# Neighbourhood attention block with gated projections, residual and RMS normalisation

A Trainium2 kernel in Tile, and a series of changes to it. Each change is traced through the code, then its result is given.

The kernel normalises 2048 rows, projects them to queries, keys, values and gates, and stages the results in DRAM. `stage_one` and `stage_two` compute value tiles with `values_of` and other projections with `seven_products`, a seven-product scheme in which each F32 operand is split into a high and a low F32R tile and summed in PSUM banks. The main loop then takes head pairs and row blocks: `scores`, an exponential with the row extreme as bias, `normalise` and `values`, with remaining projections and output rows fed in between. Pools with fixed slot counts (`wp`, `raw`, `sp`, `ev`, eight PSUM `bank` slots and others) bound what is live. Recorded tile accesses order the engines, and the `later` list decides where delayed stores and loads enter the code.

## The inputs

The reference program's inputs, by name, type and shape:

~~~text
x: float32 [1, 2048, 1024]
norm_0: float32 [1024]
w_in_0: float32 [1024, 4096]
rpb_0: float32 [16, 15, 31]
w_out_0: float32 [1024, 1024]
norm_1: float32 [1024]
w_in_1: float32 [1024, 10240]
w_out_1: float32 [1024, 1024]
norm_f: float32 [1024]
~~~

## The kernel

This version passes the check below. Parts that the changes do not touch are left out, as marked.

~~~python
from contextlib import ExitStack
import numpy as np
import concourse.bass as bass
import concourse.tile as tile
from concourse import mybir
from concourse._compat import with_exitstack
from concourse.masks import make_identity
F32 = mybir.dt.float32
F32R = mybir.dt.float32r
BF16 = mybir.dt.bfloat16
I32 = mybir.dt.int32
AF = mybir.ActivationFunctionType
OP = mybir.AluOpType
PSUM = bass.MemoryType.PSUM
DRAM = bass.MemoryType.DRAM
S, D, H, HD = 2048, 1024, 16, 64
ROWS, GW, KH, KW = 32, 64, 8, 16
NK = D // 128
NU = 4 * D // 256
NP = H // 2
RPB_ROWS, RPB_W = 26, 32
EPS = 1e-6
ROOT = (0.703952253, 2.38924456)
ROOT_K = 2 * (2 * ROOT[0]) ** 2
NF_SCALE = -2 * ROOT[0] * 0.375 * ROOT_K ** 2
NEG = -1e30
RES_BUFS, RES_EARLY = 3, 1
KEY_ROWS = [(0, 11), (4, 19), (12, 27), (20, 32)]
KEY_COLS = [(0, 24), (8, 40), (24, 56), (40, 64)]
ROW_TYPE = [0, 1, 1, 2]
COL_TYPE = [0, 1, 1, 2]
TYPE_ROWS = [(0, 11), (-4, 11), (-4, 8)]
TYPE_COLS = [(0, 24), (-8, 24), (-8, 16)]
MASK_N = [[(u1 - u0) * (v1 - v0) for v0, v1 in TYPE_COLS] for u0, u1 in TYPE_ROWS]
MASK_ALL = sum(sum(n) for n in MASK_N[:2])
LAST_ALL = sum(MASK_N[2])
KINDS = {"q": 0, "k": 4, "v": 8, "g": 12}
def mask_table():
    out = []
    for t, (u0, u1) in enumerate(TYPE_ROWS):
        T = (0, 1, 3)[t]
        for c, (v0, v1) in enumerate(TYPE_COLS):
            C = (0, 1, 3)[c]
# ... lines 44 to 58 left out
def build(ctx, tc, x, xr, xt, wg, rpb, last, w_out, n0, nf, masks, out):
    nc = tc.nc
    ctx.enter_context(tc.manual_schedule())
    dram = ctx.enter_context(tc.tile_pool(name="dram", bufs=1, space=DRAM))
    qd = [dram.tile([128, S], F32, name=f"qd{p}") for p in range(NP)]
    kd = [dram.tile([128, S], F32, name=f"kd{p}") for p in range(NP)]
    sgd = [dram.tile([128, S], F32, name=f"sgd{p}") for p in range(NP)]
    vd = [dram.tile([4, S, 128], F32, name=f"vd{u}") for u in range(2)]
    ogd = [dram.tile([128, 4, NP, 128], F32, name=f"ogd{T}") for T in range(4)]
    def pool(name, bufs):
        p = ctx.enter_context(tc.tile_pool(name=name, bufs=bufs))
        return lambda shape, dt, nm: p.tile(shape, dt, name=nm, tag=name)
    one = ctx.enter_context(tc.tile_pool(name="one", bufs=1))
    xs = pool("xs", 32)
    wp = pool("wp", 8)
    raw = pool("raw", 6)
    kp = pool("kp", 2)
    qp = pool("qp", 2)
    vp = pool("vp", 2)
    vhalf = []
    def vh(shape, dt, nm):
        if not vhalf:
            t = vp([128, 1024], dt, nm)
            vhalf.extend((t[:, :512], t[:, 512:]))
        return vhalf.pop(0)
    sp = pool("sp", 2)
    xp = pool("xp", 8)
    mkp = pool("mkp", 1)
    pt = pool("pt", 1)
    mp = pool("mp", 10)
    ep = pool("ep", 2)
    def sixths():
        t = pt([128, 3072], F32R, "sixths")
        return [t[:, i * 512:i * 512 + 512] for i in range(6)]
    lp = pool("lp", 1)
    ev = pool("ev", 8)
    rbp = pool("rbp", 3)
    tiny = ctx.enter_context(tc.tile_pool(name="tiny", bufs=6))
    banks = ctx.enter_context(tc.tile_pool(name="banks", bufs=8, space=PSUM))
    def bank(n, name):
        return banks.tile([128, n], F32, name=name, tag="bank")
    z = ev([128, 512], BF16, "z")
    nc.vector.memset(z, 0.0)
    zp = bank(512, "zp")
    for _ in range(8):
        nc.tensor.matmul(zp, z[:, :128], z, start=True, stop=True)
    ident = one.tile([128, 128], F32, name="ident")
    make_identity(nc, ident)
    ones = one.tile([128, 128], F32, name="ones")
    nc.vector.memset(ones, 1.0)
    onesr = one.tile([128, 128], F32R, name="onesr")
    rt = one.tile([128, 16], F32, name="rt")
    rth = one.tile([128, 8], F32, name="rth")
    g0 = one.tile([128, NK], F32, name="g0")
    accs = [one.tile([128, 512], F32, name=f"acc{i}") for i in range(2)]
    nc.scalar.dma_start(g0, n0)
    def rsqrt(y, m, n):
        h = tiny.tile([128, 8], I32, name="h")[:, :n]
        a = tiny.tile([128, 8], F32, name="a")[:, :n]
        nc.vector.tensor_scalar(h, m.bitcast(I32), 1, None, op0=OP.arith_shift_right)
        nc.vector.tensor_scalar(y.bitcast(I32), h, -1, 0x5F3759DF, op0=OP.mult, op1=OP.add)
        for _ in range(3):
            nc.vector.tensor_tensor(a, y, y, OP.mult)
            nc.vector.scalar_tensor_tensor(a, a, -0.5, m, op0=OP.mult, op1=OP.mult)
            nc.vector.scalar_tensor_tensor(y, a, 1.5, y, op0=OP.add, op1=OP.mult)
    MK = []
    def load_masks():
        MK.append(mkp([128, MASK_ALL], BF16, "mk"))
        nc.sync.dma_start(MK[0], masks)
# ... lines 128 to 169 left out
    def square(t, half, tile_):
        c = t // 4
        if c not in rows:
            rows[c] = tiny.tile([128, 8], F32, name="ss")
        i = 2 * (t % 4) + half
        nc.scalar.activation(tile_, tile_, AF.Square, accum_out=rows[c][:, i:i + 1])
    def stats(c):
        ss = rows.pop(c)
        m = tiny.tile([128, 8], F32, name="m")[:, :4]
# ... lines 179 to 184 left out
    def diagonal(c):
        dg = ev([128, 512], F32, "dg")
        for i in range(4):
            nc.vector.tensor_scalar(dg[:, i * 128:(i + 1) * 128], ident, rt[:, 4 * c + i:4 * c + i + 1], None,
                                    op0=OP.mult)
        dgs[c] = h, l = ev([128, 512], F32R, "dgh"), ev([128, 512], F32R, "dgl")
        nc.scalar.activation(h, dg, AF.Copy)
        nc.vector.tensor_tensor(l, dg, h.bitcast(F32), OP.subtract)
    def spread_rstd(c):
        p = bank(512, "prb")
        h, l = dgs.pop(c)
        nc.tensor.matmul(p, onesr, h, start=True, stop=False)
        nc.tensor.matmul(p, onesr, l, start=False, stop=True)
        rb[c] = rbp([128, 512], F32, "rb")
        if c < 2:
            nc.scalar.activation(lay("k", rb[c]), of("k", p), AF.Copy)
        else:
            nc.scalar.activation(rb[c], p, AF.Copy)
# ... lines 203 to 207 left out
    def units(k, j):
        return [KINDS[k] + j + i for i in range(2 if k == "v" else 1)]
# ... lines 210 to 226 left out
    AHEAD = 5
    clock = [0.0]
    runs = [0]
    def now():
        return clock[0] + 26 * runs[0]
# ... lines 232 to 237 left out
            def tiles_(a, b):
                return (a[0] // 2 * 2, a[1], b) if KINDS["v"] <= a[0] < KINDS["g"] else (*a, b)
# ... lines 240 to 251 left out
    def consume(n, asked=False, turn=False):
        for _ in range(n):
            load_ahead()
            if attending[0] and not asked and not turn:
                return
            if state["used"] == len(items) or not may_use(items[state["used"]]):
                return
            if attending[0] and now() - asked_at[items[state["used"]]] < 36 and not asked:
                return
            it = items[state["used"]]
            state["used"] += 1
            use_item(it)
# ... lines 264 to 268 left out
    def of(kind, t):
        return t.rearrange("p (r c s) -> p r s c", c=8, s=8) if kind == "k" else t.rearrange("p (n s) -> p s n", s=8)
    def lay(kind, t):
        return t.rearrange("p (r s c) -> p r s c", s=8, c=8) if kind == "k" else t.rearrange("p (s n) -> p s n", s=8)
    later = []
    def store(key, lag, f):
        n = len(later)
        while n and later[n - 1][0] > clock[0] + lag:
            n -= 1
        later.insert(n, (clock[0] + lag, key, f))
    def due(n):
        clock[0] += n
        while later and later[0][0] <= clock[0]:
            later.pop(0)[2]()
    written = set()
    def must(*keys):
        assert all(k in written for k in keys), keys
        for n in range(len(later) - 1, -1, -1):
            if later[n][1] in keys:
                for _ in range(n + 1):
                    later.pop(0)[2]()
                break
# ... lines 291 to 294 left out
    def give(kind, hp, c, t, bank_=False):
        while sum(e[1][0] in "kqg" for e in later) > 1:
            later.pop(0)[2]()
        s = slice(c * 512, c * 512 + 512)
        written.add((kind, hp, c))
        to, at = (lambda o: lay(kind, o), of(kind, t)) if bank_ else (lambda o: o, t)
        if kind == "g":
            sg = ev([128, 512], F32, "sg")
            nc.scalar.activation(to(sg), at, AF.Tanh, scale=0.5)
            nc.vector.scalar_tensor_tensor(to(sg), to(sg), 1.0, at, op0=OP.add, op1=OP.mult)
            store(("g", hp, c), 12, lambda: nc.sync.dma_start(sgd[hp][:, s], sg))
            return
        if bank_:
            t = ev([128, 512], F32, kind)
            nc.scalar.activation(to(t), at, AF.Copy, scale=HD ** -0.5 if kind == "q" else 1.0)
        elif kind == "q":
            nc.scalar.activation(t, t, AF.Copy, scale=HD ** -0.5)
        store((kind, hp, c), 12, lambda: nc.sync.dma_start((qd if kind == "q" else kd)[hp][:, s], t))
    def group(w, a, c, n):
        p = bank(512, "pp")
        for k in range(NK):
            if k in (1, 4, 7):
                consume(1)
            b = 2 * a + k // 4
            cols = slice(k % 4 * 128, k % 4 * 128 + 128)
            need(("w", w, b))
            need(("x", k, c))
            nc.tensor.matmul(p, wh[w, b][:, cols], hh[k, c], start=(k == 0), stop=False)
            yield 1
            nc.tensor.matmul(p, wh[w, b][:, cols], hl[k, c], start=False, stop=False)
            yield 1
            nc.tensor.matmul(p, wl[w, b][:, cols], hh[k, c], start=False, stop=(k == NK - 1))
            if k % 4 == 3 and n == last_use["w", w]:
                freed.add((*w, b))
            yield 1
        return p
    def evac_v(u, t, p):
        v = ev([128, 512], F32, "v")
        nc.scalar.activation(v, p, AF.Copy, scale=rth[:, t:t + 1] if t < 8 else 0.5)
        dst = vd[u].rearrange("h n d -> n h d")[t * 128:t * 128 + 128]
        written.add(("v", u, t))
        store(("v", u, t), 8, lambda: nc.sync.dma_start(dst, v.rearrange("p (h d) -> p h d", h=4)))
    order7 = (1, 6, 2, 7, 5, 4, 3)
    uses = {1: ("A11", "B11"), 2: ("A12", "B21"), 3: ("S4", "B22"), 4: ("A22", "T4"),
            5: ("S1", "T1"), 6: ("S2", "T2"), 7: ("S3", "T3")}
    quarter = {"A11": 0, "A12": 1, "A21": 2, "A22": 3}
    def seven_products(us, c0, X1, also):
        seq = [(n, P) for n in range(len(us)) for P in order7]
        last = len(us) - 1
        A, F, B, U = {}, {}, {}, {}
        made = [0]
        def load_w(n, f):
            A[n, f] = raw([128, 512], F32, "raw")
            k, j = us[n]
            b = 512 * quarter[f]
            nc.sync.dma_start(A[n, f], wg[KINDS[k] + j, :, b:b + 512])
        def form(n, P):
            src = A[n, uses[P][0]]
            F[n, P] = t = wp([128, 2, 512], F32R, "f")
            nc.scalar.activation(t[:, 0], src, AF.Copy)
            nc.vector.tensor_tensor(t[:, 1], src, t[:, 0].bitcast(F32), OP.subtract)
# ... lines 356 to 373 left out
        def keep(n):
            kind = us[n][0]
            U[n, 1] = ep([128, 512], F32, "p1")
            nc.scalar.activation(lay(kind, U[n, 1]), of(kind, B[n, 1]), AF.Copy)
        def add(n, i, P):
            kind = us[n][0]
            U[n, i] = xp([128, 512], F32, "u")
            nc.vector.tensor_tensor(lay(kind, U[n, i]), of(kind, B[n, P]), lay(kind, U[n, 1]), OP.add)
        def out_(n, a, c, P, u, then):
# ... lines 383 to 387 left out
            then.append(lambda: give(kind, 2 * j + a, c, tmp))
        def ahead(i, lead=6):
            n, j = divmod(i, 7)
            if j == 5 and n + 2 <= last:
                for f in ("A21", "A22", "A11"):
                    load_w(n + 2, f)
            if j == 0 and n + 1 <= last:
                load_w(n + 1, "A12")
            while made[0] < len(seq) and made[0] <= i + lead:
                form(*seq[made[0]])
                made[0] += 1
            f = {0: "S1", 1: "S2", 2: "S3", 4: "S4"}.get(j)
            if f and n + 1 <= last:
                sum_(n + 1, f)
        def run():
            then = []
            for i, (n, P) in enumerate(seq):
                product(n, P)
                kind, j = us[n]
                now, then = then, []
                if P == 1:
                    keep(n)
                elif P == 6:
                    add(n, "2", 6)
                elif P == 2:
                    if c0 == 0:
                        evac(kind, 2 * j, c0, B[n, 2], then)
                    else:
                        then.append(lambda kind=kind, j=j, p=B[n, 2]: give(kind, 2 * j, c0, p, True))
                elif P == 7:
                    add(n, "3", 7)
                elif P == 5:
                    out_(n, 1, c0 + 1, 5, U[n, "3"], then)
                elif P == 4:
                    out_(n, 1, c0, 4, U[n, 1], then)
                elif P == 3:
                    out_(n, 0, c0 + 1, 3, U[n, "2"], then)
                for f in now:
                    f()
                ahead(i)
                also(n - last, i - 7 * n)
            for f in then:
                f()
        return ahead, run
    def gain(f, k):
        r = 4 * (int(f[1]) - 1) + k
        return g0[:, r:r + 1]
    def load_x(c0, f, k, to, cols=slice(0, 512)):
        r, c = int(f[1]) - 1, int(f[2]) - 1 + c0
        nc.sync.dma_start(to[:, cols], xt[(4 * r + k) * 128:(4 * r + k + 1) * 128, c * 512 + cols.start:c * 512 + cols.stop])
    def normed(f, c, k, t):
        nc.vector.scalar_tensor_tensor(t, t, gain(f, k), rb[c], op0=OP.mult, op1=OP.mult)
    def split_to(h, l, t, scale):
        if scale is None:
            nc.scalar.activation(h, t, AF.Copy)
# ... lines 443 to 446 left out
    VR, W = {}, {}
    def load_v0(u, a, b, t=None, cols=slice(0, 512), by=nc.sync):
        key = u, a, b
        if key not in VR:
            VR[key] = t or raw([128, 512], F32, "raw")
        o = 512 * b
        by.dma_start(VR[key][:, cols], wg[KINDS["v"] + 2 * u + a, :, o + cols.start:o + cols.stop])
    def split_v(u, a, b, ks=(0, 1), by=None, fresh=True):
        t = VR[u, a, b].rearrange("p (k c) -> p k c", c=256)
        if ks[0] == 0 and (a == 0 if by is None else a == 1) and fresh:
            W[u, b] = wp([128, 2, 512], F32R, "wh"), wp([128, 2, 512], F32R, "wl")
        s, k = slice(a * 256, a * 256 + 256), slice(ks[0], ks[-1] + 1)
        h, l = W[u, b][0][:, k, s], W[u, b][1][:, k, s]
        if by is None:
            nc.scalar.activation(h, t[:, k], AF.Copy)
        else:
            by.tensor_copy(h, t[:, k])
        nc.vector.tensor_tensor(l, t[:, k], h.bitcast(F32), OP.subtract)
        if (a, ks[-1]) == (1, 1):
            for a in range(2):
                del VR[u, a, b]
    ps = {}
    def values_of(X1, u, ts, ks):
        for t in ts:
            if ks[0] == 0:
                ps[t] = bank(512, "pv")
        for k in ks:
            x = X1["B%d%d" % (k // 4 + 1, ts[0] // 4 % 2 + 1)][k % 4]
            h, l = W[u, k // 2][0][:, k % 2], W[u, k // 2][1][:, k % 2]
            for m, (a, b) in enumerate(((x[0], h), (x[0], l), (x[1], h))):
                for t in ts:
                    o = slice(t % 4 * 128, t % 4 * 128 + 128)
                    nc.tensor.matmul(ps[t], a[:, o], b, start=k == 0 and m == 0, stop=k == NK - 1 and m == 2)
                    due(1)
    def place_of(slot_):
        return slot_[0]([128, slot_[1]], F32R, "t")[:, :512] if isinstance(slot_, tuple) else slot_
    X2 = {}
    L2 = {}
    more_rows = {}
    def stage_one():
        us = [("k", j) for j in range(4)] + [(k, j) for j in range(4) for k in "qg"]
        X1 = {f: [(xs([128, 512], F32R, "h"), xs([128, 512], F32R, "l")) for _ in range(4)]
              for f in ("B12", "B11", "B21", "B22")}
        spot = mkp([128, 3, 512], F32, "spot")
        land = {f: [p([128, n], F32, "land")[:, :512] for _ in range(4)]
                for f, p, n in (("x22", xp, 512), ("x11", vh, 512))}
        land["x12"] = [kp([128, 960], F32, "land")[:, :512] for _ in range(2)] + [xp([128, 512], F32, "land") for _ in range(2)]
        sixth = sixths()
        land["x21"] = [spot[:, k] for k in range(3)] + [lp([128, 512], F32, "land")]
        slots = [(mp, 512)] * 8 + [(sp, 512)] * 2 + sixth[:2] + [(vh, 512)] * 4
        slots += sixth[2:] + [(mp, 512)] * 2 + [(qp, 512)] * 2
        def load(f, k):
            load_x(0, f, k, land[f][k])
        def split(f, t, k, scale=None):
            if f == "T1":
                X1.setdefault(f, []).append((xs([128, 512], F32R, "h"), xs([128, 512], F32R, "l")))
            elif f[0] == "T":
                X1.setdefault(f, []).append((place_of(slots.pop(0)), place_of(slots.pop(0))))
            split_to(*X1[f][k], t, scale and gain(scale, k))
        rows_in = {}
        def load_rows(*hs):
            for t, j in hs:
                rows_in[t, j] = mp([128, 512], F32, "row")
                nc.sync.dma_start(rows_in[t, j], xr[t * 128:t * 128 + 128, 512 * j:512 * j + 512])
        def square_rows(*hs):
            for t, j in hs:
                square(t, j, rows_in.pop((t, j)))
        def also(n, i):
# ... lines 515 to 545 left out
            if n == 0:
# ... lines 547 to 569 left out
                elif i in (4, 5):
                    for k in (0, 1) if i == 4 else (2, 3):
                        split_to(*X2["B21"][k], L2["x21"][k], None)
                    if i == 5:
                        split_v(0, 0, 2)
                        split_v(0, 1, 2)
        norms = {(-2, 3): ("x11", 0), (-2, 5): ("x11", 1), (-1, 0): ("x11", 2), (-1, 1): ("x11", 3),
                 (-1, 3): ("x21", 0), (-1, 4): ("x21", 1), (-1, 5): ("x21", 2), (-1, 6): ("x21", 3)}
        ahead, run = seven_products(us, 0, X1, also)
        parts_ = slice(0, 256), slice(256, 512)
        load_v0(0, 0, 0, cols=parts_[0], by=nc.scalar)
        load_x(0, "x11", 0, land["x11"][0], parts_[0])
        nc.scalar.activation(onesr, ones, AF.Copy)
        load_v0(0, 1, 0, cols=parts_[0])
        load_x(0, "x11", 0, land["x11"][0], parts_[1])
        load_v0(0, 0, 0, cols=parts_[1])
        load_v0(0, 1, 0, cols=parts_[1])
        load("x11", 1)
        for b in (1, 2, 3):
            for j in range(2):
                for a in range(2):
                    if b == 1:
                        load_v0(0, a, b, cols=parts_[j])
                    elif j == 0:
                        load_v0(0, a, b, ev([128, 512], F32, "raw") if b == 3 else None)
                load("x%d1" % (b // 2 + 1), (2 * b + j) % 4)
        for k in range(4):
# ... lines 597 to 642 left out
        for b in range(4):
            values_of(X1, 0, (6, 7), (2 * b, 2 * b + 1))
            if b == 0:
# ... lines 646 to 649 left out
                for t in (4, 5):
                    evac_v(0, t, ps[t])
            else:
                split_v(1, 0, b)
                split_v(1, 1, b)
        for k in range(4):
            y = ev([128, 512], F32, "y")
            a, b, c = land["x11"][k], land["x12"][k], land["x22"][k]
            nc.scalar.activation(y, b, AF.Copy, scale=gain("x12", k))
            nc.vector.tensor_tensor(b, b, a, OP.subtract)
            nc.vector.scalar_tensor_tensor(c, c, gain("x22", k), y, op0=OP.mult, op1=OP.subtract)
            nc.vector.scalar_tensor_tensor(a, a, gain("x11", k), c, op0=OP.mult, op1=OP.add)
        for t in (6, 7):
            evac_v(0, t, ps[t])
        def tile_v(t, *do):
            values_of(X1, 1, (t,), range(NK))
            for f in do:
                f()
        def t4():
            for k in range(4):
                d = land["x21"][k]
                nc.vector.scalar_tensor_tensor(d, d, gain("x21", k), land["x11"][k], op0=OP.mult, op1=OP.subtract)
        def some(f, x, *ks):
            return lambda: [split(f, land[x][k], k) for k in ks]
        def slot(*is_):
            return lambda: [ahead(i, -1) for i in is_]
        def t1(*ks):
            return lambda: [split("T1", land["x12"][k], k, "x11") for k in ks]
        v = lambda t: lambda: evac_v(1, t, ps[t])
        tile_v(4, some("T2", "x11", 0, 1, 2, 3))
        tile_v(5, v(4), t4, slot(-9), some("T3", "x22", 0, 1))
        tile_v(6, v(5), some("T3", "x22", 2, 3), slot(-8, -7))
        tile_v(7, v(6), lambda: diagonal(0), some("T4", "x21", 0), slot(-6))
        tile_v(0, v(7), lambda: spread_rstd(0), some("T4", "x21", 1), lambda: diagonal(1))
        tile_v(1, v(0), lambda: spread_rstd(1), t1(0, 1, 2))
        tile_v(2, v(1), t1(3), some("T4", "x21", 2, 3))
        values_of(X1, 1, (3,), (0, 1))
        v(2)()
        ahead(-5)
        values_of(X1, 1, (3,), (2, 3))
        ahead(-4)
        ahead(-3)
        values_of(X1, 1, (3,), (4, 5))
        ahead(-2)
        values_of(X1, 1, (3,), (6, 7))
        ahead(-1)
        v(3)()
        run()
    def stage_two():
        x12, x11, x21 = L2["x12"], L2["x11"], L2["x21"]
        x22 = [xp([128, 512], F32, "land") for _ in range(4)]
        sixth = sixths()
        for k in range(4):
            load_x(2, "x22", k, x22[k])
        slots = {"T2": [(mp, 512)] * 8,
                 "T3": [(sp, 512)] * 2 + sixth[:5] + [(lp, 512)],
                 "T4": [(vh, 512)] * 4 + [(mp, 512)] * 2 + [sixth[5], (qp, 512)]}
        def also(n, i):
            if n == 0:
                if i == 0:
                    load_ahead()
                    load_e(0, 0, xp)[0]()
                elif i == 1:
                    load_e(0, 0, xp)[1]()
                    load_masks()
                elif i == 2:
                    for f in load_e(order[1][0], 0, homes=accs):
                        f()
                if i in (1, 2, 3, 4):
                    consume(1)
                if i == 5:
                    consume(2)
                if i in (4, 5):
                    bias(0, 0, i - 4)
                if i == 3:
                    load_k(0, 0)()
                    load_q(0, 0)()
        ahead, run = seven_products(units_two, 2, X2, also)
        def pair(u, ts, *do):
            for b in range(4):
                values_of(X2, u, ts, (2 * b, 2 * b + 1))
                if b < len(do):
                    do[b]()
        def both(*fs):
            return lambda: [f() for f in fs]
        def block(f, x, *ks):
            def g():
                if f not in X2:
                    X2[f] = [(xs([128, 512], F32R, "h"), xs([128, 512], F32R, "l")) for _ in range(4)]
                for k in ks:
                    normed(f, 3, k, x[k])
                    split_to(*X2[f][k], x[k], None)
            return g
        def w(u, b):
            return lambda: [split_v(u, a, b) for a in range(2)]
        def lw(u, *bs):
            return lambda: [load_v0(u, a, b) for b in bs for a in range(2)]
        def v(u, *ts):
            return lambda: [evac_v(u, t, ps[t]) for t in ts]
        def t123(*ks):
            def g():
                for k in ks:
                    a, b, c = x11[k], x12[k], x22[k]
                    nc.vector.tensor_tensor(c, c, b, OP.subtract)
                    nc.vector.tensor_tensor(b, b, a, OP.subtract)
                    nc.vector.tensor_tensor(a, a, c, OP.add)
            return g
        def t4(*ks):
            def g():
                for k in ks:
                    nc.vector.tensor_tensor(x21[k], x21[k], x11[k], OP.subtract)
            return g
        def form(f, x, *ks):
            def g():
                for k in ks:
                    h, l = (place_of(a) for a in slots[f][2 * k:2 * k + 2])
                    X2.setdefault(f, []).append((h, l))
                    split_to(h, l, x[k], None)
            return g
        def t1(*ks):
            def g():
                for k in ks:
                    split_to(*X2["B12"][k], x12[k], None)
                X2["T1"] = X2["B12"]
            return g
        pair(0, (8, 9), both(w(0, 3), lambda: spread_rstd(3)), both(lw(1, 0), block("B12", x12, 0, 1)), block("B12", x12, 2, 3),
             block("B22", x22, 0, 1))
        pair(0, (10, 11), both(v(0, 8, 9), block("B22", x22, 2, 3)), t123(0), t123(1), lw(1, 1))
        pair(0, (12, 13), v(0, 10, 11), t123(2), t123(3), both(t4(0, 1, 2, 3), lw(1, 2)))
        pair(0, (14, 15), both(v(0, 12, 13), w(1, 0)), both(w(1, 1), lw(1, 3)), w(1, 2), w(1, 3))
        pair(1, (12,), v(0, 14, 15), form("T2", x11, 0), form("T2", x11, 1))
        pair(1, (13,), both(v(1, 12), form("T2", x11, 2)), form("T2", x11, 3))
        pair(1, (14,), both(v(1, 13), form("T3", x22, 0)), form("T3", x22, 1))
        pair(1, (15,), both(v(1, 14), lambda: ahead(-9, -1)), form("T3", x22, 2), form("T3", x22, 3))
        pair(1, (8,), both(v(1, 15), lambda: ahead(-8, -1)), t1(0), t1(1), lambda: ahead(-7, -1))
        pair(1, (9,), both(v(1, 8), t1(2)), t1(3), lambda: ahead(-6, -1), form("T4", x21, 0))
        pair(1, (10,), both(v(1, 9), form("T4", x21, 1)), form("T4", x21, 2), form("T4", x21, 3))
        pair(1, (11,), both(v(1, 10), lambda: ahead(-5)), lambda: ahead(-4), both(lambda: ahead(-3), lambda: ahead(-2)),
             both(lambda: ahead(-1), v(1, 11)))
        for k in range(4):
            hh[k, 2], hl[k, 2] = X2["B11"][k]
            hh[k, 3], hl[k, 3] = X2["B12"][k]
            hh[4 + k, 2], hl[4 + k, 2] = X2["B21"][k]
            hh[4 + k, 3], hl[4 + k, 3] = X2["B22"][k]
        run()
    def projections():
        for n, (kind, j, ph, c) in enumerate(halves):
            state["half"] = n
            w = (KINDS[kind] + j, ph)
            for a in range(2):
                if n == len(halves) - 5 and a == 0:
                    for k in range(RES_EARLY):
                        load_res(*turns_[k])
                if n == len(halves) - 1:
                    if a == 0:
                        load_og(0)
# ... lines 806 to 808 left out
                consume(1)
                p = yield from group(w, a, c, n)
                state["event"] = clock[0]
                give(kind, 2 * j + a, c, p, True)
            state["done_halves"] = n + 1
    KT, VT, QT, EM, SG, E = {}, {}, {}, {}, {}, {}
    LAST, stored_at = {}, {}
    order = [(p, 0) for p in range(NP)] + [(p, T) for p in range(NP) for T in (1, 2)] + [(p, 3) for p in range(NP)]
    pairs = [(p, T, (h, h + 1)) for p, T in order for h in (0, 2)]
    N = len(pairs)
    lastp = {T: p for p, T in order}
    def slot(T, p):
        return 7 if p == lastp[T] else p - (p > lastp[T])
    def width(C):
        return KEY_COLS[C][1] - KEY_COLS[C][0]
    def load_k(p, T):
        r0, r1 = KEY_ROWS[T]
        n = (r1 - r0) * GW
        must(*[("k", p, c) for c in range(r0 // 8, (r1 + 7) // 8)])
        def keys():
            t = kp([128, 960], F32, "kt")
            KT[p, T] = t.rearrange("p (r c) -> p r c", c=GW)
            nc.sync.dma_start(t[:, :n], kd[p][:, r0 * GW:r1 * GW])
        return keys
    def load_q(p, T):
        must(("q", p, T))
        def queries():
            QT[p, T] = qp([128, 512], F32, "q")
            nc.sync.dma_start(QT[p, T], qd[p][:, T * 512:T * 512 + 512])
        return queries
    def load_v(p, T):
        r0, r1 = KEY_ROWS[T]
        must(*[("v", p // 4, t) for t in range(r0 // 2, (r1 + 1) // 2)])
        rows = vd[p // 4][p % 4].rearrange("(k s) d -> k s d", s=8)[8 * r0:8 * r1]
        VT[p, T] = t = vp([128, 1024], F32, "vt").rearrange("p (s d) -> p s d", s=8)
        nc.sync.dma_start(t[:8 * (r1 - r0)], rows)
    def load_sg(p, T):
        must(("g", p, T))
        SG[p, T] = sp([128, 512], F32, "sgt")
        nc.sync.dma_start(SG[p, T], sgd[p][:, T * 512:T * 512 + 512])
    def load_e(p, ty, pool_=None, homes=None):
# ... lines 850 to 854 left out
        return [lambda: rows(0), lambda: rows(1)]
    def bias(p, ty, cty):
        m0 = sum(sum(n) for n in MASK_N[:ty]) + sum(MASK_N[ty][:cty])
        (u0, u1), (v0, v1) = TYPE_ROWS[ty], TYPE_COLS[cty]
# ... lines 859 to 865 left out
    def load_last(p):
# ... lines 867 to 874 left out
        for cty, n in enumerate(MASK_N[2]):
            for s in range(2):
                EM[p, 2, cty, s] = t = ts.pop(0)[:, :n]
                fs.append(lambda t=t, a=at, n=n, s=s: nc.sync.dma_start(t, last[2 * p + s, :, a:a + n]))
            at += n
        return fs
    X, PT, O, ST = {}, {}, {}, {}
    def scores(i, between=None):
        p, T, cs = pairs[i]
        kt, qt = KT[p, T], QT[p, T]
        r0, r1 = KEY_ROWS[T]
        got = []
        for C in cs:
            c0, c1 = KEY_COLS[C]
            qs = slice(C * 128, C * 128 + 128)
            pst = [bank((r1 - r0) * (c1 - c0), f"s{s}") for s in range(2)]
            for s in range(2):
                a = slice(s * 64, s * 64 + 64)
                nc.tensor.matmul(pst[s], qt[a, qs], kt[a, :r1 - r0, c0:c1].rearrange("p r (s c) -> p s r c", c=8), start=True, stop=True)
            got.append((C, pst))
        ST[i] = st = tiny.tile([128, 12], F32, name="st")
        for j, (C, pst) in enumerate(got):
            n = (r1 - r0) * width(C)
            X[i, C] = [xp([128, 512], F32, f"x{s}")[:, :n] for s in range(2)]
            for s in range(2):
                o = 2 * j + s
                nc.vector.tensor_tensor_reduce(X[i, C][s], pst[s], EM[p, ROW_TYPE[T], COL_TYPE[C], s], -1.0, 1e38,
                                               OP.add, OP.min, st[:, o:o + 1])
            if between and j == 0:
                between()
            for s in range(2):
                o = 2 * j + s
                nc.scalar.activation(X[i, C][s], X[i, C][s], AF.Exp, bias=st[:, o:o + 1], scale=-1.0,
                                     accum_out=st[:, 4 + o:5 + o])
    def normalise(i, both=False, between=None):
        st = ST.pop(i)
        nc.vector.reciprocal(st[:, 8:12], st[:, 4:8])
        for j, C in enumerate(pairs[i][2]):
            if j and between:
                between()
            for s in range(2):
                o = 8 + 2 * j + s
                if both and j:
                    nc.scalar.activation(X[i, C][s], X[i, C][s], AF.Copy, scale=st[:, o:o + 1])
                else:
                    nc.gpsimd.tensor_scalar(X[i, C][s], X[i, C][s], st[:, o:o + 1], 1.0, op0=OP.mult, op1=OP.mult)
    def split(C):
        return [b for b in strips(C) if b[3] == 128], [b for b in strips(C) if b[3] == 64]
# ... lines 923 to 1016 left out
    RES, G, Y = {}, {}, {}
    tiles = S // 128
    def parts(n):
        T, i = divmod(n, 4)
        return NK - 1 if T == 3 and i < 2 else NK
    def og_ready(n):
        T = n // 4
        return all(("og", p, T) in written and clock[0] - stored_at[p, T] >= 12 for p in range(NP)
                   if slot(T, p) < parts(n))
    def whole(n):
        return parts(n) == NK or n // 4 in LAST
# ... lines 1028 to 1032 left out
    def load_res(n, j):
        RES[n, j] = rbp([128, 512], F32, "xr")
        nc.sync.dma_start(RES[n, j], x[n * 128:n * 128 + 128, 512 * j:512 * j + 512])
# ... lines 1036 to 1048 left out
    def add_rows(n, j, ps):
        xr = RES.pop((n, j))
        state["event"] = clock[0]
        if j == 0:
            Y[n] = [], tiny.tile([128, 8], F32, name="st3")
        y, st = (raw if j else ev)([128, 512], F32, "y"), Y[n][1]
        Y[n][0].append(y)
        if n == tiles - 1:
            cut = [slice(0, 256), slice(256, 512)] if j else [slice(0, 512)]
            for s in cut:
                nc.vector.tensor_tensor(y[:, s], ps[:, s], xr[:, s], OP.add)
            for k, s in enumerate(cut):
                to = st[:, (j if k == 0 else 5):(j if k == 0 else 5) + 1]
                nc.scalar.activation(xr[:, s], y[:, s], AF.Square, scale=0.5 ** 0.5, accum_out=to)
            if j == 0:
                nc.vector.tensor_scalar(st[:, 6:7], st[:, 0:1], 0.5 * D * EPS, None, op0=OP.add)
                nc.scalar.activation(st[:, 7:8], st[:, 6:7], AF.Sqrt)
            else:
                nc.vector.tensor_scalar(st[:, 7:8], st[:, 1:2], st[:, 6:7], None, op0=OP.add)
            w = (raw if j else ev)([128, 512], F32, "yw")
            nc.vector.scalar_tensor_tensor(w, y, 0.5 ** 0.5 / NF_SCALE, late["nf"][j], op0=OP.mult, op1=OP.mult)
            Y[n][0][j] = w
            squared[0] += 1
            return
        nc.vector.tensor_tensor(y, ps, xr, OP.add)
        def square():
            nc.scalar.activation(xr, y, AF.Square, scale=0.5 ** 0.5, accum_out=st[:, j:j + 1])
            squared[0] += 1
        store(("y", n, j), 5, square)
    def finish(n):
        y, st = Y[n]
        h, r, a = st[:, 2:3], st[:, 3:4], st[:, 4:5]
        def root():
            if n == tiles - 1:
                nc.scalar.activation(h, st[:, 5:6], AF.Sqrt, bias=st[:, 7:8], scale=1.0)
                nc.vector.reciprocal(r, h)
                return
            nc.vector.tensor_scalar(h, st[:, 0:1], st[:, 1:2], 0.5 * D * EPS, op0=OP.add, op1=OP.add)
            nc.vector.tensor_scalar(a.bitcast(I32), h.bitcast(I32), 1, None, op0=OP.arith_shift_right)
            nc.vector.tensor_scalar(r.bitcast(I32), a.bitcast(I32), -1, 0x5EDFFFF9, op0=OP.mult, op1=OP.add)
            nc.vector.scalar_tensor_tensor(a, r, h, r, op0=OP.mult, op1=OP.mult)
            nc.vector.scalar_tensor_tensor(r, a, 0.5 * ROOT[1], r, op0=OP.subtract, op1=OP.mult)
            nc.vector.scalar_tensor_tensor(a, r, h, r, op0=OP.mult, op1=OP.mult)
            nc.vector.scalar_tensor_tensor(a, a, 10 / (3 * ROOT_K), a, op0=OP.subtract, op1=OP.mult)
            nc.vector.scalar_tensor_tensor(r, a, 5 / ROOT_K ** 2, r, op0=OP.add, op1=OP.mult)
        def scale():
            if n == tiles - 1:
                nc.scalar.activation(y[0], y[0], AF.Copy, scale=r)
                nc.vector.tensor_scalar(y[1], y[1], r, None, op0=OP.mult)
            else:
                for j in range(2):
# ... lines 1100 to 1112 left out
    def run_roots(most=99):
        while roots and most and (roots[0][0] <= clock[0] or ended[0]):
            most -= 1
            _, n, root, scale, send = roots.pop(0)
            root()
            store(("y", n), 18, scale)
            store(("y", n), 36, send)
# ... lines 1120 to 1124 left out
    def rows_due():
        n = ready["split"]
        return (n < ready["loaded"] and "turn" in ready and place[n] <= ready["turn"] + 3 and now() - late["loaded_at"][n] >= 40 and whole(n) \
                and sum(1 if hasattr(g, "rearrange") else 2 for g in G.values()) <= 6)
    def split_rows():
        n = ready["split"]
        if rows_due():
            split_og(n)
            ready["split"] += 1
            return True
    def outputs():
        loaded_at = late["loaded_at"] = {0: -1e9, 1: -1e9}
        def more_rows():
            load_res(*turns_[ready["res"]])
            ready["res"] += 1
        def ahead(k, i=0):
            n = ready["loaded"]
            if n < tiles and place[n] <= k + 4 and og_ready(n):
                load_og(n)
                loaded_at[n] = now()
                ready["loaded"] += 1
            if ready["res"] < min(squared[0] + RES_BUFS, k + 3, len(turns_)):
                more_rows()
            n = ready["split"]
            ready["turn"] = k
            if ended[0] and n < ready["loaded"] and place[n] <= k + 2 and now() - loaded_at[n] >= 28 and whole(n):
                split_og(n)
                ready["split"] += 1
# ... lines 1153 to 1198 left out
    def feed(n, calm=0):
        credit[0] += n
        while credit[0] > 0 or credit[0] > -calm_debt and clock[0] - state["event"] < calm:
            if alive[0]:
                got = next(fill, None)
                if got is None:
                    alive[0] = False
                    continue
            else:
                got = next(outs, None)
                if got is None:
                    due(max(credit[0], 0.0))
                    credit[0] = min(credit[0], 0.0)
                    return
            credit[0] -= got
            due(got)
    def later_loads(fs, lag, step):
        for k, f in enumerate(fs):
            store(("load",), lag + k * step, f)
    def all_loads():
        while any(e[1][0] == "load" for e in later):
            later.pop(0)[2]()
    def next_sums(m):
        return next((n for n in range(m + 1, cycles) if order[n][1] < 2), None)
# ... lines 1223 to 1237 left out
    def tables(m, *ctys):
        p, T = order[m]
        for cty in ctys:
            bias(p, ROW_TYPE[T], cty)
    pair_steps = range(10, 24, 2)
    stage_one()
    stage_two()
    attending[0] = True
    for m in range(cycles + 1):
        a = amount[m] - 8
        begin(m)
        feed(8)
        if m:
            due_here = []
            quiet[0] = True
            if a < 12 and m > 8 and m % 2:
                normalise(2 * m - 1, True, lambda: due_here.append(split_rows() or consume(1, turn=True)))
            else:
                normalise(2 * m - 1, True)
            if a > 12:
                run_roots()
            elif not rows_due():
                run_roots(1)
            for k in range(3):
                if m == 1 and k == 2:
                    pass
                elif a > 12 or not any(due_here) and (k < 1 or k < 2 and m > 8 and m % 2 == 0):
                    got = split_rows()
                    due_here.append(got)
                    if not got:
                        consume(1, turn=True)
                    elif a < 12 and m % 2 == 0 and len(items) - state["used"] == 8:
                        feed(a * 0.2)
                        consume(1, turn=True)
                feed(a * 0.2)
        else:
            feed(a * 0.6)
        quiet[0] = False
        feed(a * 0.4, 8 if a > 12 else 4)
        sums = next_sums(m) == m + 1
        if m:
            turns(m - 1)
            first_sums = m + 2 if m + 2 in pair_steps else m + 1 if sums and m + 1 not in pair_steps else None
            if first_sums:
                after = tiny.tile([128, 12], F32, name="st")
                nc.gpsimd.tensor_scalar(after[:88, 0:1], PT[m - 1][:88, 1, 0:1], ones[:88, 0:1], 1.0, op0=OP.mult, op1=OP.mult)
                tables(first_sums, 0, 1)
        if m == cycles:
            all_loads()
            feed(6)
        else:
            scores(2 * m)
            if sums:
                tables(m + 1, 2)
            if m == 0:
                feed(first)
            scores(2 * m + 1, lambda: normalise(2 * m))
            if m == 0:
                consume(2, turn=True)
        if m:
            values(2 * m - 2)
# ... lines 1299 to 1311 left out
def kernel(**inputs):
# ... lines 1313 to 1347 left out
    args = [nc.dram_tensor(f"in_{n}_dram", a.shape, mybir.dt.from_np(a.dtype), kind="ExternalInput").ap()
            for n, a in arrays.items()]
    args.append(nc.dram_tensor("out_0_dram", (S, D), F32, kind="ExternalOutput").ap())
# ... lines 1351 to 1356 left out
~~~

## The check

Each version is built for the chip and then run in the instruction-level simulator with its race detector on. The run must end, and the outputs must be finite and agree with the reference within bounds. A version can fail by a data race (a PSUM bank conflict among them), a semaphore race, a deadlock, NaN or inf, wrong values, a read of memory that it has not written, or a refusal by the build. The simulator fills memory that was never written with NaN and refuses most reads of bytes that still belong to an earlier tile. Tile gives a tile its slot at its first write; tiles of one tag take their slots in the order in which the code first writes them, while other ready work may be reordered; a deadlock over slots is found when the kernel is built.

## Change 1, to the kernel above

~~~diff
--- before.py
+++ after.py
@@ -330,7 +330,10 @@
         return p
     def evac_v(u, t, p):
         v = ev([128, 512], F32, "v")
-        nc.scalar.activation(v, p, AF.Copy, scale=rth[:, t:t + 1] if t < 8 else 0.5)
+        scale = rth[:, t:t + 1] if t < 8 else 0.5
+        nc.scalar.activation(v, p[0] if isinstance(p, tuple) else p, AF.Copy, scale=scale)
+        if isinstance(p, tuple):
+            nc.vector.scalar_tensor_tensor(v, p[1], scale, v, op0=OP.mult, op1=OP.add)
         dst = vd[u].rearrange("h n d -> n h d")[t * 128:t * 128 + 128]
         written.add(("v", u, t))
         store(("v", u, t), 8, lambda: nc.sync.dma_start(dst, v.rearrange("p (h d) -> p h d", h=4)))
@@ -478,6 +481,18 @@
                     o = slice(t % 4 * 128, t % 4 * 128 + 128)
                     nc.tensor.matmul(ps[t], a[:, o], b, start=k == 0 and m == 0, stop=k == NK - 1 and m == 2)
                     due(1)
+    def values_halved(X1, u, t, ks):
+        if ks[0] == 0:
+            ps[t] = bank(512, "pv"), bank(512, "pw")
+        o = slice(t % 4 * 128, t % 4 * 128 + 128)
+        for k in ks:
+            x = X1["B%d%d" % (k // 4 + 1, t // 4 % 2 + 1)][k % 4]
+            h, l = W[u, k // 2][0][:, k % 2], W[u, k // 2][1][:, k % 2]
+            for m, (a, b) in enumerate(((x[0], h), (x[0], l), (x[1], h))):
+                for r in range(2):
+                    q = slice(64 * r, 64 * r + 64)
+                    nc.tensor.matmul(ps[t][r], a[q, o], b[q], start=k == 0 and m == 0, stop=k == NK - 1 and m == 2)
+                due(1)
     def place_of(slot_):
         return slot_[0]([128, slot_[1]], F32R, "t")[:, :512] if isinstance(slot_, tuple) else slot_
     X2 = {}
@@ -662,7 +677,7 @@
         for t in (6, 7):
             evac_v(0, t, ps[t])
         def tile_v(t, *do):
-            values_of(X1, 1, (t,), range(NK))
+            values_halved(X1, 1, t, range(NK))
             for f in do:
                 f()
         def t4():
@@ -683,15 +698,15 @@
         tile_v(0, v(7), lambda: spread_rstd(0), some("T4", "x21", 1), lambda: diagonal(1))
         tile_v(1, v(0), lambda: spread_rstd(1), t1(0, 1, 2))
         tile_v(2, v(1), t1(3), some("T4", "x21", 2, 3))
-        values_of(X1, 1, (3,), (0, 1))
+        values_halved(X1, 1, 3, (0, 1))
         v(2)()
         ahead(-5)
-        values_of(X1, 1, (3,), (2, 3))
+        values_halved(X1, 1, 3, (2, 3))
         ahead(-4)
         ahead(-3)
-        values_of(X1, 1, (3,), (4, 5))
+        values_halved(X1, 1, 3, (4, 5))
         ahead(-2)
-        values_of(X1, 1, (3,), (6, 7))
+        values_halved(X1, 1, 3, (6, 7))
         ahead(-1)
         v(3)()
         run()
~~~

This change makes stage one's second round of value tiles accumulate two 64-row halves of each contraction into separate banks, which `evac_v` scales and adds. Two things are to be checked: whether the eight `bank` slots cover every `pv` and `pw` held until its `evac_v` runs, and whether each half's `start` and `stop` flags and the sum in `evac_v` give the full scaled product.

`tile_v` issues `values_halved` before its callbacks, and for tiles 5, 6, 7, 0, 1 and 2 the first callback is `v` of the preceding tile. Two banks of the old tile and two of the new make four. `spread_rstd` takes one `prb` only after that `v`, beside two. `evac_v(0, t, ps[t])` for tiles 6 and 7 stands before `tile_v(4)`, and tile 3 holds its two beside `ps[2]` until `v(2)`. Eight slots cover this, and no evacuation needs a later matmul.

Each bank receives eight `k` times three `m`, 24 matmuls. `start` is set at `k == 0 and m == 0` for both `r`, `stop` at `k` 7, `m` 2. The Trainium skill's PSUM page says a first matmul clears written-bits only in its own bank, and different row tiles must not share one at the same time; here each half has its own. Rows 0 to 63 and 64 to 127 cover the contraction. `evac_v` writes `scale` times `p[0]`, then adds `scale` times `p[1]`, so `v` is the full scaled product.

Verdict: it passes the check.

Result: the version passed the check.

## Change 2, on top of change 1

~~~diff
--- before.py
+++ after.py
@@ -792,15 +792,13 @@
         pair(0, (10, 11), both(v(0, 8, 9), block("B22", x22, 2, 3)), t123(0), t123(1), lw(1, 1))
         pair(0, (12, 13), v(0, 10, 11), t123(2), t123(3), both(t4(0, 1, 2, 3), lw(1, 2)))
         pair(0, (14, 15), both(v(0, 12, 13), w(1, 0)), both(w(1, 1), lw(1, 3)), w(1, 2), w(1, 3))
-        pair(1, (12,), v(0, 14, 15), form("T2", x11, 0), form("T2", x11, 1))
-        pair(1, (13,), both(v(1, 12), form("T2", x11, 2)), form("T2", x11, 3))
-        pair(1, (14,), both(v(1, 13), form("T3", x22, 0)), form("T3", x22, 1))
-        pair(1, (15,), both(v(1, 14), lambda: ahead(-9, -1)), form("T3", x22, 2), form("T3", x22, 3))
-        pair(1, (8,), both(v(1, 15), lambda: ahead(-8, -1)), t1(0), t1(1), lambda: ahead(-7, -1))
-        pair(1, (9,), both(v(1, 8), t1(2)), t1(3), lambda: ahead(-6, -1), form("T4", x21, 0))
-        pair(1, (10,), both(v(1, 9), form("T4", x21, 1)), form("T4", x21, 2), form("T4", x21, 3))
-        pair(1, (11,), both(v(1, 10), lambda: ahead(-5)), lambda: ahead(-4), both(lambda: ahead(-3), lambda: ahead(-2)),
-             both(lambda: ahead(-1), v(1, 11)))
+        pair(1, (12, 13), both(v(0, 14, 15), form("T2", x11, 0)), form("T2", x11, 1), form("T2", x11, 2), form("T2", x11, 3))
+        pair(1, (14, 15), both(v(1, 12, 13), form("T3", x22, 0)), both(form("T3", x22, 1), lambda: ahead(-9, -1)),
+             form("T3", x22, 2), form("T3", x22, 3))
+        pair(1, (8, 9), both(v(1, 14, 15), lambda: ahead(-8, -1)), t1(0, 1), both(lambda: ahead(-7, -1), t1(2)),
+             both(t1(3), lambda: ahead(-6, -1), form("T4", x21, 0)))
+        pair(1, (10, 11), both(v(1, 8, 9), form("T4", x21, 1)), both(form("T4", x21, 2), lambda: ahead(-5)),
+             both(form("T4", x21, 3), lambda: ahead(-4), lambda: ahead(-3)), both(lambda: ahead(-2), lambda: ahead(-1), v(1, 10, 11)))
         for k in range(4):
             hh[k, 2], hl[k, 2] = X2["B11"][k]
             hh[k, 3], hl[k, 3] = X2["B12"][k]
~~~

This change computes stage two's `u = 1` value tiles in pairs instead of singly, regrouping the `form`, `t1`, `ahead` and `v` callbacks. Two things are to be checked: whether the `wp` slots that `ahead` takes for `F` are released by reads of `W[1, b]` that need nothing later, and whether `t1` overwrites `X2["B12"]` only after tiles 12 to 15 have read it.

`W[1, 0]` to `W[1, 3]`, a `wh` and a `wl` each, fill the eight `wp` slots. The calls `ahead(-9, -1)` to `ahead(-6, -1)` have `i + lead` below zero and form no `F`. In the last pair, `ahead(-5)` forms two `F` tiles after tiles 10 and 11 have read `W[1, 0]` and `W[1, 1]`, the final readers of those four slots. `ahead(-4)` and `ahead(-3)` form two more after `W[1, 2]`, and `ahead(-2)` and `ahead(-1)` two after `W[1, 3]`. Demands of 2, 4 and 6 meet 4, 6 and 8 slots whose readers are already issued. Those matmuls read `W`, `X2["B11"]` and `X2["B21"]`, and no `F`; their banks number four with `ps[8]` and `ps[9]`. No wait points forward.

In `values_of`, `ts[0] // 4 % 2 + 1` is 2 for the pairs of tiles 12 to 15, so they read `B12` and `B22`; it is 1 for tiles 8 to 11. `t1` first appears in the second callback of `pair(1, (8, 9), ...)`, behind every `values_of` call that reads `B12`. Its writes carry a write-after-read dependency on those matmuls, so nothing is overwritten early.

Verdict: it passes the check.

Result: the version passed the check.

## Change 3, to the kernel above

~~~diff
--- before.py
+++ after.py
@@ -81,7 +81,7 @@
             t = vp([128, 1024], dt, nm)
             vhalf.extend((t[:, :512], t[:, 512:]))
         return vhalf.pop(0)
-    sp = pool("sp", 2)
+    sp = pool("sp", 1)
     xp = pool("xp", 8)
     mkp = pool("mkp", 1)
     pt = pool("pt", 1)
~~~

This change reduces the `sp` pool from two buffers to one. Two things are to be checked: whether the `(sp, 512)` entries of `slots` in `stage_one` and `stage_two` never need two `sp` tiles live at once, and whether each `SG[p, T]` that `load_sg` fills is fully read before the next one needs its slot.

`slots` in `stage_one` starts with eight `(mp, 512)` entries and then `[(sp, 512)] * 2`. `split` pops two entries per piece. The four `T2` pieces in `tile_v(4)` use the `mp` entries, so the first `T3` piece, in `tile_v(5)`, pops both `sp` entries. Its `h` and `l` are two tiles of one tag that now has one slot.

`split_to` fills `h` first, with `nc.scalar.activation(h, t, AF.Copy)`, and `h` takes the slot. The write of `l` then waits for a slot. `h` is released only after its last reader, and the pair stays in `X1["T3"]` for product 7, whose `uses` entry is `("S3", "T3")`, issued by `run()` at the end of `stage_one`. That product needs `l` as well. So `l` waits for `h`, `h` for product 7, and product 7 for `l`: two live tiles, one slot.

`stage_two` lists `[(sp, 512)] * 2` for `T3` again, a second fault, but `stage_one()` is called first. That first circle does not involve the `SG` loads, so they decide nothing; the build ends in a deadlock.

Verdict: it deadlocks.

Result: the version deadlocked.

~~~text
DeadlockException: Deadlock detected!
Tile t_764 (needed by I-766, InstTensorTensor from kernel.py::443) is waiting for a slot of tag 'sp' of pool 'sp' (bufs=1); all of that tag's slots are held by t_763.
If the tiles on a line above must be live at the same time, raise bufs= for their tag or give some of them another tag.
  line 1351, in kernel: with tile.TileContext(nc) as tc:
~~~

## Change 4, to the kernel above

This one passes the check and is taken as given; a later change starts from it.

~~~diff
--- before.py
+++ after.py
@@ -73,6 +73,7 @@
     wp = pool("wp", 8)
     raw = pool("raw", 6)
     kp = pool("kp", 2)
+    khp = pool("khp", 1)
     qp = pool("qp", 2)
     vp = pool("vp", 2)
     vhalf = []
@@ -81,7 +82,7 @@
             t = vp([128, 1024], dt, nm)
             vhalf.extend((t[:, :512], t[:, 512:]))
         return vhalf.pop(0)
-    sp = pool("sp", 2)
+    sp = pool("sp", 1)
     xp = pool("xp", 8)
     mkp = pool("mkp", 1)
     pt = pool("pt", 1)
@@ -104,8 +105,6 @@
         nc.tensor.matmul(zp, z[:, :128], z, start=True, stop=True)
     ident = one.tile([128, 128], F32, name="ident")
     make_identity(nc, ident)
-    ones = one.tile([128, 128], F32, name="ones")
-    nc.vector.memset(ones, 1.0)
     onesr = one.tile([128, 128], F32R, name="onesr")
     rt = one.tile([128, 16], F32, name="rt")
     rth = one.tile([128, 8], F32, name="rth")
@@ -493,7 +492,7 @@
         land["x12"] = [kp([128, 960], F32, "land")[:, :512] for _ in range(2)] + [xp([128, 512], F32, "land") for _ in range(2)]
         sixth = sixths()
         land["x21"] = [spot[:, k] for k in range(3)] + [lp([128, 512], F32, "land")]
-        slots = [(mp, 512)] * 8 + [(sp, 512)] * 2 + sixth[:2] + [(vh, 512)] * 4
+        slots = [(mp, 512)] * 8 + [(sp, 512), (khp, 960)] + sixth[:2] + [(vh, 512)] * 4
         slots += sixth[2:] + [(mp, 512)] * 2 + [(qp, 512)] * 2
         def load(f, k):
             load_x(0, f, k, land[f][k])
@@ -579,7 +578,7 @@
         parts_ = slice(0, 256), slice(256, 512)
         load_v0(0, 0, 0, cols=parts_[0], by=nc.scalar)
         load_x(0, "x11", 0, land["x11"][0], parts_[0])
-        nc.scalar.activation(onesr, ones, AF.Copy)
+        nc.scalar.activation(onesr, ident, AF.Copy, scale=0.0, bias=1.0)
         load_v0(0, 1, 0, cols=parts_[0])
         load_x(0, "x11", 0, land["x11"][0], parts_[1])
         load_v0(0, 0, 0, cols=parts_[1])
@@ -702,7 +701,7 @@
         for k in range(4):
             load_x(2, "x22", k, x22[k])
         slots = {"T2": [(mp, 512)] * 8,
-                 "T3": [(sp, 512)] * 2 + sixth[:5] + [(lp, 512)],
+                 "T3": [(sp, 512), (khp, 960)] + sixth[:5] + [(lp, 512)],
                  "T4": [(vh, 512)] * 4 + [(mp, 512)] * 2 + [sixth[5], (qp, 512)]}
         def also(n, i):
             if n == 0:
@@ -812,6 +811,8 @@
                 give(kind, 2 * j + a, c, p, True)
             state["done_halves"] = n + 1
     KT, VT, QT, EM, SG, E = {}, {}, {}, {}, {}, {}
+    KH, QH = {}, {}
+    SPLIT = (0, 1, 2, 3)
     LAST, stored_at = {}, {}
     order = [(p, 0) for p in range(NP)] + [(p, T) for p in range(NP) for T in (1, 2)] + [(p, 3) for p in range(NP)]
     pairs = [(p, T, (h, h + 1)) for p, T in order for h in (0, 2)]
@@ -830,6 +831,15 @@
             KT[p, T] = t.rearrange("p (r c) -> p r c", c=GW)
             nc.sync.dma_start(t[:, :n], kd[p][:, r0 * GW:r1 * GW])
         return keys
+    def split_kq(p, T):
+        n = (KEY_ROWS[T][1] - KEY_ROWS[T][0]) * GW
+        kt, qt = KT[p, T].rearrange("p r c -> p (r c)"), QT[p, T]
+        kh, qh = khp([128, 960], F32R, "kh"), lp([128, 512], F32R, "qh")
+        nc.scalar.activation(kh[:, :n], kt[:, :n], AF.Copy)
+        nc.vector.tensor_tensor(kt[:, :n].bitcast(F32R), kt[:, :n], kh[:, :n].bitcast(F32), OP.subtract)
+        nc.scalar.activation(qh, qt, AF.Copy)
+        nc.vector.tensor_tensor(qt.bitcast(F32R), qt, qh.bitcast(F32), OP.subtract)
+        KH[p, T], QH[p, T] = kh.rearrange("p (r c) -> p r c", c=GW), qh
     def load_q(p, T):
         must(("q", p, T))
         def queries():
@@ -888,9 +898,15 @@
             c0, c1 = KEY_COLS[C]
             qs = slice(C * 128, C * 128 + 128)
             pst = [bank((r1 - r0) * (c1 - c0), f"s{s}") for s in range(2)]
-            for s in range(2):
-                a = slice(s * 64, s * 64 + 64)
-                nc.tensor.matmul(pst[s], qt[a, qs], kt[a, :r1 - r0, c0:c1].rearrange("p r (s c) -> p s r c", c=8), start=True, stop=True)
+            terms = [(qt, kt)]
+            if T in SPLIT:
+                qh, kh, ql, kl = QH[p, T], KH[p, T], qt.bitcast(F32R), kt.bitcast(F32R)
+                terms = [(qh, kh), (qh, kl), (ql, kh)]
+            for n, (q, k) in enumerate(terms):
+                for s in range(2):
+                    a = slice(s * 64, s * 64 + 64)
+                    nc.tensor.matmul(pst[s], q[a, qs], k[a, :r1 - r0, c0:c1].rearrange("p r (s c) -> p s r c", c=8),
+                                     start=n == 0, stop=n == len(terms) - 1)
             got.append((C, pst))
         ST[i] = st = tiny.tile([128, 12], F32, name="st")
         for j, (C, pst) in enumerate(got):
@@ -1254,6 +1270,8 @@
                 normalise(2 * m - 1, True, lambda: due_here.append(split_rows() or consume(1, turn=True)))
             else:
                 normalise(2 * m - 1, True)
+            if m < cycles and order[m][1] in SPLIT:
+                split_kq(*order[m])
             if a > 12:
                 run_roots()
             elif not rows_due():
@@ -1271,6 +1289,7 @@
                         consume(1, turn=True)
                 feed(a * 0.2)
         else:
+            split_kq(*order[0])
             feed(a * 0.6)
         quiet[0] = False
         feed(a * 0.4, 8 if a > 12 else 4)
@@ -1280,7 +1299,7 @@
             first_sums = m + 2 if m + 2 in pair_steps else m + 1 if sums and m + 1 not in pair_steps else None
             if first_sums:
                 after = tiny.tile([128, 12], F32, name="st")
-                nc.gpsimd.tensor_scalar(after[:88, 0:1], PT[m - 1][:88, 1, 0:1], ones[:88, 0:1], 1.0, op0=OP.mult, op1=OP.mult)
+                nc.gpsimd.tensor_scalar(after[:88, 0:1], PT[m - 1][:88, 1, 0:1], ident[:88, 0:1], 1.0, op0=OP.mult, op1=OP.mult)
                 tables(first_sums, 0, 1)
         if m == cycles:
             all_loads()
~~~

## Change 5, on top of change 1

~~~diff
--- before.py
+++ after.py
@@ -698,15 +698,15 @@
         tile_v(0, v(7), lambda: spread_rstd(0), some("T4", "x21", 1), lambda: diagonal(1))
         tile_v(1, v(0), lambda: spread_rstd(1), t1(0, 1, 2))
         tile_v(2, v(1), t1(3), some("T4", "x21", 2, 3))
-        values_halved(X1, 1, 3, (0, 1))
+        values_of(X1, 1, (3,), (0, 1))
         v(2)()
         ahead(-5)
-        values_halved(X1, 1, 3, (2, 3))
+        values_of(X1, 1, (3,), (2, 3))
         ahead(-4)
         ahead(-3)
-        values_halved(X1, 1, 3, (4, 5))
+        values_of(X1, 1, (3,), (4, 5))
         ahead(-2)
-        values_halved(X1, 1, 3, (6, 7))
+        values_of(X1, 1, (3,), (6, 7))
         ahead(-1)
         v(3)()
         run()
@@ -741,10 +741,12 @@
                     load_q(0, 0)()
         ahead, run = seven_products(units_two, 2, X2, also)
         def pair(u, ts, *do):
-            for b in range(4):
-                values_of(X2, u, ts, (2 * b, 2 * b + 1))
-                if b < len(do):
-                    do[b]()
+            for n, t in enumerate(ts):
+                for b in range(4):
+                    values_halved(X2, u, t, (2 * b, 2 * b + 1))
+                    i = (4 * n + b) // len(ts)
+                    if (4 * n + b) % len(ts) == len(ts) - 1 and i < len(do):
+                        do[i]()
         def both(*fs):
             return lambda: [f() for f in fs]
         def block(f, x, *ks):
~~~

This change returns tile 3 of stage one to `values_of` and makes `pair` run its tiles one after another through `values_halved`, with callbacks spread between. Two things are to be checked: whether `w(1, b)` can obtain `wp` slots while tile 15 still has to read `W[0, b]`, and whether the `bank` slots cover the `pv` and `pw` tiles awaiting `evac_v`.

`W[0, 0]` to `W[0, 3]` fill the eight `wp` slots when `pair(0, (14, 15), ...)` starts. With two tiles, `do[0]` and `do[1]` follow the second and fourth part of tile 14, `do[2]` and `do[3]` the same parts of tile 15. By the same rule `w(0, 3)` still precedes tile 8's fourth part, which reads `W[0, 3]`. Here `w(1, 0)` is coded before tile 15 reads `W[0, 0]`, and its first write waits for those matmuls. They follow tile 14's with no callback matmul between, and read `W[0, b]`, `X2["B12"]` and `X2["B22"]`, written earlier, never `W[1, b]`. `w(1, 1)` and `w(1, 2)` wait for tile 15's second and third parts in the same direction; `lw(1, 3)` needs `raw` slots that `w(1, 0)` empties. Every wait ends.

Tile 14 brings the banks to six, with `ps[12]` and `ps[13]` pending, as tiles 10 and 12 do behind the pairs before them. `v(0, 12, 13)` is coded before `w(1, 0)`, so the evacuation is not queued behind that wait, and four banks return before `ps[15]` takes two. `pair(1, (12,), ...)` again holds six until `v(0, 14, 15)`; later single tiles hold four. Tile 3 has one bank, which `evac_v` takes through its `isinstance` test. Eight slots suffice.

Verdict: it passes the check.

Result: the version passed the check.

## Change 6, on top of change 4

~~~diff
--- before.py
+++ after.py
@@ -701,7 +701,7 @@
         for k in range(4):
             load_x(2, "x22", k, x22[k])
         slots = {"T2": [(mp, 512)] * 8,
-                 "T3": [(sp, 512), (khp, 960)] + sixth[:5] + [(lp, 512)],
+                 "T3": [(sp, 512)] * 2 + sixth[:5] + [(lp, 512)],
                  "T4": [(vh, 512)] * 4 + [(mp, 512)] * 2 + [sixth[5], (qp, 512)]}
         def also(n, i):
             if n == 0:
~~~

This change takes the first two `T3` pieces in `stage_two` from `sp` instead of one from `sp` and one from `khp`. Two things are to be checked: whether `sp` has a slot for each of the two tiles of `X2["T3"][0]` while both are live, and whether `khp` passes correctly from its tile in `stage_one` to the first `kh` of `split_kq`.

`form("T3", x22, 0)` takes entries 0 and 1 of `slots["T3"]`, now both `(sp, 512)`. `place_of` makes a new tile for each, so `h` and `l` of `X2["T3"][0]` both carry the tag `sp`. The version it starts from gives that pool one buffer.

Once the `sp` tile of `stage_one` is released, `split_to` writes `h` with `nc.scalar.activation(h, t, AF.Copy)` and `h` takes the slot. `l` must wait for it. `h` is kept in `X2["T3"]` for product 7, whose `uses` entry is `("S3", "T3")`, issued by `run()` at the end of `stage_two`. Product 7 needs `l` too. `l` waits for the release of `h`, that release for product 7, and product 7 for `l`: two tiles live together, one slot, and the circle is closed.

`khp` also has one buffer. Its `stage_one` tile is the low half of `X1["T3"][0]`, done with that stage's products; `stage_two` now takes none, and `kh` in `split_kq` comes after it. That handover is in order, but the build deadlocks over `sp` in `stage_two`.

Verdict: it deadlocks.

Result: the version deadlocked.

~~~text
DeadlockException: Deadlock detected!
Tile t_3400 (needed by I-3402, InstTensorTensor from kernel.py::442) is waiting for a slot of tag 'sp' of pool 'sp' (bufs=1); all of that tag's slots are held by t_3399.
Tile t_3533 (needed by I-3534, InstActivation from kernel.py::441) is waiting for a slot of tag 'vp' of pool 'vp' (bufs=2); all of that tag's slots are held by land_2898, land_2899.
If the tiles on a line above must be live at the same time, raise bufs= for their tag or give some of them another tag.
  line 1370, in kernel: with tile.TileContext(nc) as tc:
~~~
